# A change to a kernel

A Trainium2 kernel in Tile for eight cores. Each change is traced through the code before it is run; then its result is given, and at the end why.

## The inputs

From the reference program:

~~~python
D_MODEL = 1024
BATCH = 1
SEQ = 512
DEPTH = 1
CTX_LEN = 256
GRID_W = 64
ATTN_HEADS = 8
ATTN_KV_HEADS = 2
ATTN_GROUP = ATTN_HEADS // ATTN_KV_HEADS
HEAD_DIM = 128
ROPE_AXIS_DIM = HEAD_DIM // 2
ROPE_THETA = 10000.0
Q_BLOCK = 128
GDN_HEADS = 8
GDN_DK = 128
GDN_DV = 128
GDN_CHUNK = 64
SHORT_CONV = 3
D_FF = 2816
FFN_CONV = 3
NORM_EPS = 1e-6
ATTN_Q_W = ATTN_HEADS * HEAD_DIM
ATTN_KV_W = ATTN_KV_HEADS * HEAD_DIM
GDN_QK_W = GDN_HEADS * GDN_DK
GDN_V_W = GDN_HEADS * GDN_DV
GDN_CONV_W = 2 * GDN_QK_W + GDN_V_W
IN_SPLITS = (ATTN_KV_W, ATTN_KV_W, GDN_CONV_W, 2 * GDN_HEADS, 2 * GDN_HEADS, ATTN_Q_W, GDN_V_W, 2 * D_MODEL)
CTX_COLS = 2 * ATTN_KV_W + GDN_CONV_W + 4 * GDN_HEADS
IN_COLS = CTX_COLS + ATTN_Q_W + GDN_V_W + 2 * D_MODEL
kernel_name = 'hybrid_gqa_gdn_convffn_prefix_block'
_drawn_inputs = setup_float32
def setup_float32(seed: int = 0) -> dict:
    key = jax.random.key(0)
    ks = jax.random.split(key, 22)
    f32 = jnp.float32
    def dense(k, shape, fan_in, s=1.0):
        return s * (fan_in ** -0.5) * jax.random.normal(k, shape, f32)
    dt = jnp.exp(jax.random.uniform(ks[10], (DEPTH, 2, GDN_HEADS), f32,
                                    minval=math.log(1e-3), maxval=math.log(1e-1)))
    return {
        'x': jax.random.normal(ks[0], (BATCH, SEQ, D_MODEL), f32),
        'c': jax.random.normal(ks[1], (BATCH, D_MODEL), f32),
        'ctx': jax.random.normal(ks[2], (BATCH, CTX_LEN, D_MODEL), f32),
        'c_ctx': jax.random.normal(ks[3], (D_MODEL,), f32),
        'w_mod': dense(ks[4], (DEPTH, D_MODEL, 6 * D_MODEL), D_MODEL, 0.5),
        'b_mod': 0.02 * jax.random.normal(ks[5], (DEPTH, 6 * D_MODEL), f32),
        'w_in': dense(ks[6], (DEPTH, D_MODEL, IN_COLS), D_MODEL),
        'q_norm_w': 1.0 + 0.05 * jax.random.normal(ks[7], (DEPTH, HEAD_DIM), f32),
        'k_norm_w': 1.0 + 0.05 * jax.random.normal(ks[8], (DEPTH, HEAD_DIM), f32),
        'conv_qkv_w': dense(ks[9], (DEPTH, SHORT_CONV, GDN_CONV_W), SHORT_CONV),
        'a_log': jnp.log(jax.random.uniform(ks[11], (DEPTH, 2, GDN_HEADS), f32, minval=1.0, maxval=16.0)),
        'dt_bias': dt + jnp.log(-jnp.expm1(-dt)),
        'gdn_norm_w': 1.0 + 0.05 * jax.random.normal(ks[12], (DEPTH, GDN_DV), f32),
        'w_pa': dense(ks[13], (DEPTH, ATTN_Q_W, D_MODEL), ATTN_Q_W),
        'w_pd': dense(ks[14], (DEPTH, GDN_V_W, D_MODEL), GDN_V_W),
        'w_out': dense(ks[15], (DEPTH, D_MODEL, D_MODEL), D_MODEL),
        'w_up': dense(ks[16], (DEPTH, D_MODEL, 2 * D_FF), D_MODEL),
        'ffn_conv_w': dense(ks[17], (DEPTH, FFN_CONV, 2 * D_FF), FFN_CONV),
        'ffn_conv_b': 0.02 * jax.random.normal(ks[18], (DEPTH, 2 * D_FF), f32),
        'w_down': dense(ks[19], (DEPTH, D_FF, D_MODEL), D_FF),
        'final_norm_w': 1.0 + 0.05 * jax.random.normal(ks[20], (D_MODEL,), f32),
    }
def setup_float32(seed=0):
    import zlib
    import numpy as np
    out = dict(_drawn_inputs(seed))
    spreads = {}
    factors = {'ctx': 5.821,
     'c_ctx': 3.131,
     'b_mod': 2.933,
     'q_norm_w': 8.0,
     'k_norm_w': 8.0,
     'gdn_norm_w': 8.0,
     'ffn_conv_b': 8.0}
    for name, (base, spread) in spreads.items():
        noise = np.random.default_rng([zlib.crc32(name.encode()), seed]).standard_normal(out[name].shape)
        drawn = base * np.exp(spread * noise) if base else spread * noise
        out[name] = jnp.asarray(drawn.astype(out[name].dtype))
    for name, factor in factors.items():
        out[name] = (out[name] * factor).astype(out[name].dtype)
    return out
def setup_inputs():
    return {k: jnp.asarray(v).astype(jnp.bfloat16) for k, v in setup_float32(0).items()}
~~~

## The kernel

This version passes the check below. Parts that the changes do not touch are left out, as marked.

~~~python
import numpy as np
import ml_dtypes
import concourse.bass as bass
from concourse import mybir
BF = mybir.dt.bfloat16
F32 = mybir.dt.float32
ALU = mybir.AluOpType
ACTF = mybir.ActivationFunctionType
AX = mybir.AxisListType
GROUPS = [list(range(8))]
EPS = 1e-6
ARENA = 206 * 1024
def input_shard_spec():
    r = ("core_a", "core_b", "hbm")
    return {
        "a_log": (None, None, r),
        "dt_bias": (None, None, r),
        "w_down": (None, r, None),
    }
def _consts():
    i = np.arange(128)
    ident = np.eye(128)
# ... lines 23 to 28 left out
    for d in range(2):
        col = (i % 2) == d
        tgt = i + (1 if d == 0 else -1)
        blocks.append(ident - ((i[None, :] == tgt[:, None]) & col[:, None]))
    for d in range(2):
        for lv in range(1, 7):
            b = 1 << lv
            cols = i[((i // b) % 2) == d]
            tgt = (cols // b) + (1 if d == 0 else -1)
            blocks.append((i[:, None] == cols[None, :]).astype(np.float64) - ((i[:, None] // b) == tgt[None, :]))
    cb = np.concatenate(blocks, axis=1).astype(ml_dtypes.bfloat16)
    pair = ((i[:, None] % 64) == (i[None, :] % 64)).astype(np.float32)
# ... lines 41 to 43 left out
    cid = np.tile(np.arange(64, dtype=np.float32), rows)
# ... lines 45 to 47 left out
    C = np.stack([cos, cos], axis=2).reshape(n, 128)
    S = np.stack([-sin, sin], axis=2).reshape(n, 128)
    C = C.reshape(4, 128, 128).transpose(1, 0, 2).reshape(128, 512)
    S = S.reshape(4, 128, 128).transpose(1, 0, 2).reshape(128, 512)
    cf = np.concatenate([pair, C, S], axis=1).astype(np.float32)
    return cb, cf
class Arena:
    def __init__(self, pool, size):
        self.pool, self.size, self.used, self.peak, self.where = pool, size, [], 0, {}
    def tile(self, shape, dt, name, a, b, at=None):
        n = int(np.prod(shape[1:])) * (4 if dt == F32 else 2)
# ... lines 59 to 68 left out
        assert off + n <= self.size, (name, n, off, a, b)
        self.used.append((off, n, a, b, name))
        self.peak = max(self.peak, off + n)
        self.where[name] = off
        return self.pool.tile(list(shape), dt, name=name, offset=off)
def kernel(tc, ins, outs):
# ... lines 75 to 78 left out
    eye_d = nc.inline_tensor(np.eye(8).astype(ml_dtypes.bfloat16), name="eyeconst")
    x = ins["x"][0]
    ctx = ins["ctx"][0]
    w_in = ins["w_in"][0]
    w_mod = ins["w_mod"][0]
    w_up = ins["w_up"][0]
    out = outs[0][0]
    A = nc.scalar
    V = nc.vector
    G = nc.gpsimd
    S = nc.sync
    PE = nc.tensor
    pid = S.partition_id()
    vpid = V.partition_id()
    from contextlib import ExitStack
    with ExitStack() as es:
        sb = es.enter_context(tc.sbuf_pool(name="sb", bufs=1))
        ps = es.enter_context(tc.psum_pool(name="ps", bufs=5))
        pf = es.enter_context(tc.psum_pool(name="pf", bufs=3))
        ar = Arena(sb, ARENA)
        def T(name, shape, dt=BF, st=None, to=None, at=None):
            return ar.tile(shape, dt, name, st, st if to is None else to, at)
        NOSYNC = mybir.DependencyInfo(mybir.DependencyClass.NoSync, mybir.DependencyReason.DATA)
        phase = {"pre": None, "cur": []}
        def table(name):
            pre = A.preload_act_table_set(name)
            for i_ in phase["cur"]:
                tc.add_manual_dep(pre.ins, i_.ins.name, NOSYNC, reason="act table order")
            phase["pre"], phase["cur"] = pre, [pre]
        def act(*a, **k):
            i_ = A.activation(*a, **k)
            tc.add_manual_dep(i_.ins, phase["pre"].ins.name, NOSYNC, reason="act table order")
            phase["cur"].append(i_)
            return i_
        SILU_SET, LNEXP, EXPT = "silu_and_others", "natural_log_exp_and_others", "exp_and_others"
        epsc = {}
        def eps_col(v):
            return epsc[v][:]
        def rpow(out_, in_):
            n = in_.shape[1]
            return G.tensor_tensor(out_, in_, eps_col(-0.5)[0:in_.shape[0]].to_broadcast([in_.shape[0], n]), ALU.pow)
        def chain(*ins_):
            for a_, b_ in zip(ins_, ins_[1:]):
                tc.add_manual_dep(b_.ins, a_.ins.name, NOSYNC, reason="engine order")
        def rsqrt(out_, in_, scale, eps, st):
            src = T(f"rsq{nc.next_id()}", [128, in_.shape[1]], F32, st, st + 1)
            return V.tensor_scalar(src[:], in_, scale, eps, ALU.mult, ALU.add), rpow(out_, src[:])
        def sigmoid_tile(out_, in_, tmp):
            act(tmp, in_, ACTF.Exp, scale=-1.0)
            act(tmp, tmp, ACTF.Ln, bias=eps_col(1.0))
            act(out_, tmp, ACTF.Exp, scale=-1.0)
        def PS(shape=(128, 512), dt=F32):
            return ps.tile(list(shape), dt, name="psg", tag="psg")
        def PF(shape=(128, 512), dt=F32):
            return pf.tile(list(shape), dt, name="psf", tag="psf")
        def a2a(dst, src, stream):
            with tc.collective(replica_groups=GROUPS, shared_outs=[dst], sems=1, stream=stream) as cc:
                (rv,) = cc.sems
                inc = cc.remote_dma_broadcast_einops(dst, src, remote_sem=rv, rearrange="R p S f -> S p R f")
                cc.wait_inc(rv, inc, acquire=[dst])
        def ag(dst, src, stream):
            with tc.collective(replica_groups=GROUPS, shared_outs=[dst], sems=1, stream=stream) as cc:
                (rv,) = cc.sems
                inc = cc.remote_dma_broadcast_einops(dst, src, remote_sem=rv, repeat="R p f -> S p R f")
                cc.wait_inc(rv, inc, acquire=[dst])
        rowsc = T("rowsc", [16, 128], BF, 0)
        A.dma_start(out=rowsc[0:8, :], in_=ins["c"][0].rearrange("(a f) -> a f", f=128))
        A.dma_start(out=rowsc[8:16, :], in_=ins["c_ctx"][:].rearrange("(a f) -> a f", f=128))
        cb = T("cb", [128, 256], BF, 0, 9)
        A.dma_start(out=cb[:], in_=cb_d[:, 0:256])
        xt = [T(f"xt{i}", [128, 1024], BF, 0) for i in range(6)]
        XORD = [2, 3, 4, 5, 0, 1]
        def xload(i):
            S.dma_start(out=xt[i][:], in_=ctx[128 * i:128 * i + 128, :] if i < 2 else x[128 * i - 256:128 * i - 128, :])
        for i in XORD[:2]:
            xload(i)
        wm1 = T("wm1", [128, 8, 256], BF, 0)
        S.dma_start(out=wm1[:], in_=w_mod[:, bass.ds(pid * 256, 256)].rearrange("(k p) c -> p k c", p=128))
        rowsb = T("rowsb", [48, 128], BF, 0)
        S.dma_start(out=rowsb[:], in_=ins["b_mod"][0].rearrange("(a f) -> a f", f=128))
        rowsw = T("rowsw", [9, 128], BF, 0)
        for j in range(3):
            S.dma_start(out=rowsw[3 * j:3 * j + 3, :],
                        in_=ins["conv_qkv_w"][0][:, bass.ds(pid * 128 + 1024 * j, 128)])
        for i in XORD[2:]:
            xload(i)
        def wload(name, off, to):
            t = T(name, [128, 8, 128], BF, 0, to)
            i_ = S.dma_start(out=t[:], in_=w_in[:, bass.ds(off, 128)].rearrange("(k p) c -> p k c", p=128))
            if name != "wgk":
                held(i_)
            return t
        wgk = wload("wgk", pid * 128 + 1536, 1)
        hold = []
        def held(i_):
            if hold:
                tc.add_manual_dep(i_.ins, hold[0].ins.name, NOSYNC, reason="load order")
            else:
                hold.append(i_)
            return i_
        wdb32 = T("wdb32", [128, 8, 32], BF, 0, 1)
        held(S.dma_start(out=wdb32[:], in_=w_in[:, 3584:3616].rearrange("(k p) c -> p k c", p=128)))
        oneh = T("oneh", [128, 8], BF, 0, 1)
        held(S.dma_start(out=oneh[:], in_=eye_d[bass.ds(pid, 1), :].partition_broadcast(128)))
        al = T("al", [128, 2], BF, 0, 2)
        held(S.dma_start(out=al[:], in_=ins["a_log"][0].rearrange("a b -> (a b)").partition_broadcast(128)))
        dtb = T("dtb", [128, 2], BF, 0, 2)
        held(S.dma_start(out=dtb[:], in_=ins["dt_bias"][0].rearrange("a b -> (a b)").partition_broadcast(128)))
        wgv = wload("wgv", pid * 128 + 2560, 1)
        cm = T("cm", [128, cb_np.shape[1] - 256], BF, 0, 4)
        held(S.dma_start(out=cm[:], in_=cb_d[:, 256:cb_np.shape[1]]))
        wgq = wload("wgq", pid * 128 + 512, 4)
        wz = wload("wz", pid * 128 + 4640, 4)
        kvh = pid // 4
        waq = wload("waq", pid * 128 + 3616, 4)
        wak = wload("wak", kvh * 128, 4)
        wav = wload("wav", kvh * 128 + 256, 4)
        pairt = T("pairt", [128, 128], F32, 0, 9)
        held(S.dma_start(out=pairt[:], in_=cf_d[:, 0:128]))
        ctabt = T("ctabt", [128, 512], F32, 0, 4)
        held(S.dma_start(out=ctabt[:], in_=cf_d[:, 128:640]))
        stabt = T("stabt", [128, 512], F32, 0, 4)
        held(S.dma_start(out=stabt[:], in_=cf_d[:, 640:1152]))
        qw = T("qw", [128, 128], BF, 0, 4)
        held(S.dma_start(out=qw[:], in_=ins["q_norm_w"][0].partition_broadcast(128)))
        kw = T("kw", [128, 128], BF, 0, 4)
        held(S.dma_start(out=kw[:], in_=ins["k_norm_w"][0].partition_broadcast(128)))
        gnw = T("gnw", [128, 128], BF, 0, 4)
        held(S.dma_start(out=gnw[:], in_=ins["gdn_norm_w"][0].partition_broadcast(128)))
        xs = T("xs", [128, 512], BF, 0, 6)
        for h in range(2):
            held(S.dma_start(out=xs[64 * h:64 * h + 64, :], in_=x[bass.ds(pid * 64, 64), 512 * h:512 * h + 512]))
        wm2 = T("wm2", [128, 8, 512], BF, 0, 4)
        held(S.dma_start(out=wm2[:], in_=w_mod[:, bass.ds(pid * 512 + 2048, 512)].rearrange("(k p) c -> p k c", p=128)))
        rows2 = T("rows2", [8, 352], BF, 0, 6)
        FT = [(0, 128), (128, 128), (256, 96)]
        for gv in range(2):
            held(S.dma_start(out=rows2[4 * gv:4 * gv + 3, :], in_=ins["ffn_conv_w"][0][:, bass.ds(pid * 352 + 2816 * gv, 352)]))
            held(S.dma_start(out=rows2[4 * gv + 3:4 * gv + 4, :], in_=ins["ffn_conv_b"][0:1, bass.ds(pid * 352 + 2816 * gv, 352)]))
        fwb = T("fwb", [128, 512], BF, 0, 9)
        for h in range(2):
            held(S.dma_start(out=fwb[64 * h:64 * h + 64, :],
                        in_=ins["final_norm_w"][512 * h:512 * h + 512].partition_broadcast(64)))
        def bigload(name, src, a, b, at=None):
            t = T(name, [128, 8, 1024], BF, a, b, at)
            held(S.dma_start(out=t[:], in_=src.rearrange("(k p) c -> p k c", p=128)))
            return t
# ... lines 226 to 230 left out
        def lvmask(d, lv):
            o = 768 + (d * 6 + lv - 1) * 64
            return cm[:, o:o + 64]
# ... lines 234 to 248 left out
        def transp(out_ap, in_ap):
            PE.transpose(out_ap, in_ap, ident)
        table(LNEXP)
        c_ps = PS((128, 16), BF)
        PE.transpose(c_ps[:], rowsc[:], ident[0:16, 0:16])
        cT = T("cT", [128, 16], BF, 0, 5)
        csg = T("csg", [128, 16], F32, 0)
        sigmoid_tile(csg[:], c_ps[:], csg[:])
        cT_w = V.tensor_tensor(cT[:], csg[:], c_ps[:], ALU.mult)
        cT2 = cT[:].rearrange("p (v k) -> p v k", v=2)
        m1_ps = PF((128, 4))
        for j in range(2):
            for k in range(8):
# ... lines 262 to 265 left out
        m1a = T("m1a", [128, 8, 4], F32, 0)
        ag(m1a[:], m1s[:], "m1")
        SYNC = mybir.DependencyInfo(mybir.DependencyClass.Sync, mybir.DependencyReason.DATA)
        tc.add_manual_dep(hold[0].ins, m1s_w.ins.name, SYNC, reason="the modulation gather goes first")
        sm_ps = PF((128, 64), BF)
        PE.transpose(sm_ps[:, 0:48], rowsb[:], ident[0:48, 0:48])
        smT = T("smT", [128, 48], F32, 0, 5)
        sm_w = V.tensor_copy(smT[:], sm_ps[:, 0:48])
        cw_ps = PF((128, 16), BF)
        PE.transpose(cw_ps[:, 0:9], rowsw[:], ident[0:9, 0:9])
        cwT = T("cwT", [128, 9], F32, 0, 2)
# ... lines 277 to 285 left out
        xl_ps = [PS((128, 2, 512), BF) for _ in range(4)]
        xc_ps = [PS((128, 4, 256), BF), PF((128, 4, 256), BF)]
        vq, pq, scq = [], [], []
        for n_, i in enumerate(XORD):
            if n_ == 5:
                A.activation(sqb[:, 0:512], xt[i][:, 0:512], ACTF.Square, accum_out=ssx[:, i:i + 1])
                vq.append(V.scalar_tensor_tensor(sq[:, 0:512], xt[i][:, 512:1024], 1.0, xt[i][:, 512:1024], ALU.mult, ALU.mult, accum_out=ssh[:]))
                vq.append(V.tensor_tensor(ssx[:, i:i + 1], ssx[:, i:i + 1], ssh[:], ALU.add))
            elif n_ == 1:
                vq.insert(0, V.scalar_tensor_tensor(sq[:], xt[i][:], 1.0, xt[i][:], ALU.mult, ALU.mult, accum_out=ssx[:, i:i + 1]))
            else:
                A.activation(sqb[:], xt[i][:], ACTF.Square, accum_out=ssx[:, i:i + 1])
            v_, p_ = rsqrt(rx[:, i:i + 1], ssx[:, i:i + 1], 1.0 / 1024, EPS, 0)
            vq.append(v_)
            pq.append(p_)
            vq += scq
            if n_ == 1:
# ... lines 303 to 314 left out
        for d in range(2):
            yt_c.append(G.tensor_copy(Yt[d][:].rearrange("p l u f -> p (l u) f"), ident.unsqueeze(1).to_broadcast([128, 36, 128])))
        hT = T("hT", [128, 8, 768], BF, 0, 4)
        mod1 = T("mod1", [128, 16, 2], F32, 0)
        mod1_w = V.tensor_tensor(mod1[:], m1a[:].rearrange("p r (j v) -> p (r j) v", j=2),
# ... lines 320 to 322 left out
        for q in range(4):
            for k in (2 * q, 2 * q + 1):
                o_, i_ = hT[:, k, 256:768], xl_ps[q][:, k % 2, :]
                if q % 2 == 0:
                    V.tensor_scalar(o_, i_, mod1[:, 8 + k, 0:1], mod1[:, k, 0:1], ALU.mult, ALU.add)
                else:
                    A.activation(o_, i_, ACTF.Identity, bias=mod1[:, k, 0:1], scale=mod1[:, 8 + k, 0:1])
        for k in range(8):
            o_, i_ = hT[:, k, 0:256], xc_ps[k // 4][:, k % 4, :]
            if k < 3:
                A.activation(o_, i_, ACTF.Identity, bias=mod1[:, k, 1:2], scale=mod1[:, 8 + k, 1:2])
            else:
                ht_w = V.tensor_scalar(o_, i_, mod1[:, 8 + k, 1:2], mod1[:, k, 1:2], ALU.mult, ALU.add)
        wdb = T("wdb", [128, 8, 4], BF, 0, 1)
        wdbt = T("wdbt", [128, 8, 4, 8], BF, 0, 1)
        wdbt_w = G.tensor_tensor(wdbt[:].rearrange("p k g h -> p (k g) h"), wdb32[:].rearrange("p k (g h) -> p (k g) h", h=8),
                        oneh[:].unsqueeze(1).to_broadcast([128, 32, 8]), ALU.mult)
        with nc.allow_low_precision(reason="one-hot selection"):
            chain(ht_w, V.tensor_reduce(wdb[:], wdbt[:], AX.X, ALU.add))
        chain(*pq, wdbt_w, *yt_c)
        db_ps = PF((128, 24))
        for i in range(6):
            for k in range(8):
                PE.matmul(db_ps[:, 4 * i:4 * i + 4], hT[:, k, 128 * i:128 * i + 128], wdb[:, k, :],
                          start=(k == 0), stop=(k == 7))
        def proj_col(w, tok0, n, P=PS):
            t = P((128, n))
            for k in range(8):
                PE.matmul(t[:], w[:, k, :], hT[:, k, tok0:tok0 + n], start=(k == 0), stop=(k == 7))
            return t
        V.tensor_copy(xkl[:, 1:513], proj_col(wgk, 256, 512)[:])
# ... lines 354 to 363 left out
        for i_ in (V.tensor_copy(dtf[:], dtb[:]), V.tensor_copy(alf[:], al[:])):
            tc.add_manual_dep(i_.ins, ht_w.ins.name, NOSYNC, reason="after the modulation")
# ... lines 366 to 368 left out
        V.tensor_tensor(dan[:], dan[:], dav[:], ALU.min)
        act(sp[:], dan[:], ACTF.Exp)
        act(sp[:], sp[:], ACTF.Ln, bias=eps_col(1.0))
        V.scalar_tensor_tensor(sp[:], dav[:], 0.0, sp[:], ALU.max, ALU.add)
        act(nega[:], alf[:], ACTF.Exp)
        for d in range(2):
            V.tensor_scalar(la[:, d, :], sp[:, d, :], nega[:, d:d + 1], -1.0, ALU.mult, ALU.mult)
        lbeta = T("lbeta", [128, 2, 6], F32, 1, 2)
        act(lbeta[:], db3[:, 0:2, :], ACTF.Exp, scale=-1.0)
        act(lbeta[:], lbeta[:], ACTF.Ln, bias=eps_col(1.0))
        act(beta[:], lbeta[:], ACTF.Exp, scale=-1.0)
        HALF = [[0, 1, 2], [3, 4, 5]]
        table(EXPT)
        def conv_tok(xl, xc, j0, chunks, P=PS):
            t = P((128, len(chunks), 128))
            for n_, c in enumerate(chunks):
                src, o = (xc, c * 128) if c < 2 else (xl, (c - 2) * 128)
                for j in range(3):
                    PE.matmul(t[:, n_, :], src[:, o + j:o + j + 128], dg[:, j0 + j, :], start=(j == 0), stop=(j == 2))
            return t
        A.copy(xvl[:, 1:513], proj_col(wgv, 256, 512, PF)[:])
        A.copy(xvc[:, 1:257], proj_col(wgv, 0, 256, PF)[:])
        kraw = T("kraw", [128, 6, 128], BF, 1, 4)
        vv = T("vv", [128, 6, 128], BF, 1, 4)
# ... lines 393 to 398 left out
        def silu_conv(dst, xl, xc, j0, chunks, P=PS):
            y = conv_tok(xl, xc, j0, chunks, P)
            a, b = chunks[0], chunks[-1] + 1
            act(tnh[:, a:b, :], y[:], ACTF.Tanh)
            V.scalar_tensor_tensor(dst[:, a:b, :], tnh[:, a:b, :], 1.0, y[:], ALU.add, ALU.mult)
        for chunks in HALF:
# ... lines 405 to 420 left out
        HALF = [[0, 1, 2], [3, 4, 5]]
# ... lines 422 to 428 left out
        ecols = T("ecols", [128, 36], F32, 1, 4)
        act(ecols[:], cols[:], ACTF.Exp)
        egam = ecols[:, 0:12].rearrange("p (d c) -> p d c", d=2)
        gl = ecols[:, 12:24].rearrange("p (d c) -> p d c", d=2)
# ... lines 433 to 437 left out
        for d in range(2):
            V.tensor_tensor(lst[d][:], strict[d].unsqueeze(1).to_broadcast([128, 6, 128]),
                            la[:, d, :].unsqueeze(2).to_broadcast([128, 6, 128]), ALU.mult)
            for chunks in HALF:
                t = PS((128, 3, 128))
                a, b = chunks[0], chunks[-1] + 1
                for n_, c in enumerate(chunks):
                    PE.matmul(t[:, n_, :], lst[d][:, c, :], tri[d], start=True, stop=True)
                act(dec[d][:, a:b, :], t[:], ACTF.Exp)
                for c in chunks:
                    V.scalar_tensor_tensor(decb[d][:, c, :], dec[d][:, c, :], beta[:, d, c:c + 1], strict[1 - d], ALU.mult, ALU.mult)
        STR = [(0, 0), (1, 0), (0, 3), (1, 3)]
        def half(ap, lv, sel):
            return ap.rearrange("p (m two b) -> p m two b", two=2, b=1 << lv)[:, :, sel, :]
        def halfu(ap, lv, sel):
            return ap.rearrange("p u (m two b) -> p u m two b", two=2, b=1 << lv)[:, :, :, sel, :]
        TB = [T(f"TB{s}", [128, 2, 3, 128], BF, 2, 4) for s in range(4)]
        Tm = [TB[s][:, 0, :, :] for s in range(4)]
        TT = [TB[s][:, 1, :, :] for s in range(4)]
        def TTc(d, c):
            return TT[d + 2 * (c // 3)][:, c % 3, :]
        def both(s, lv, sc):
            ap = TB[s][:]
            b = 1 << lv
            return bass.AP(ap.tensor, ap.offset + sc * b,
                           [list(ap.ap[0]), [384 + (1 - 2 * sc) * b, 2], [2 * b, 192 // b], [1, b]])
        ATI = [T(f"ATI{s}", [128, 3, 128], BF, 2, 3) for s in range(4)]
# ... lines 465 to 472 left out
        for chunks in HALF:
            silu_conv(vv, xvl, xvc, 6, chunks, PF)
        Q = [PS((128, 2, 3, 64)) for s in range(4)]
        for lv in range(1, 7):
# ... lines 477 to 491 left out
            for s, (d, u0) in enumerate(STR):
                if lv < 6:
                    A.copy(both(s, lv, d), Q[s][:].rearrange("p w u (m b) -> p w (u m) b", b=b))
                else:
                    inv_end = A.copy(halfu(TT[s], lv, 1 - d), Q[s][:, 1, :, :].rearrange("p u (m b) -> p u m b", b=b))
        A.copy(xql[:, 1:513], proj_col(wgq, 256, 512)[:])
        for d in range(2):
            t = PS()
            for l in range(4):
                PE.matmul(t[:, 128 * l:128 * l + 128], la[:, d, 2 + l:3 + l].to_broadcast([128, 128]), tri[d],
                          start=True, stop=True)
            act(Erow[d][:], t[:], ACTF.Exp)
        qps = PS()
        for j in range(3):
            PE.matmul(qps[:], dg[:, j, :], xql[:, j:j + 512], start=(j == 0), stop=(j == 2))
        qT = T("qT", [128, 512], BF, 2, 4)
        qsg = T("qsg", [128, 512], F32, 2, 4)
        act(qsg[:], qps[:], ACTF.Tanh)
        V.scalar_tensor_tensor(qT[:], qsg[:], 1.0, qps[:], ALU.add, ALU.mult)
        rk = T("rk", [128, 6], F32, 2, 4)
# ... lines 512 to 540 left out
        for l in range(4):
            PE.matmul(t[:, l, :], khT[:, 2 + l, :], qT[:, 128 * l:128 * l + 128], start=True, stop=True)
        for d in range(2):
            V.tensor_tensor(pT[d][:].rearrange("p (l f) -> p l f", l=4), t[:], decm[d][:], ALU.mult)
        qE = [T(f"qE{d}", [128, 512], BF, 3, 4) for d in range(2)]
        for d in range(2):
            G.tensor_tensor(qE[d][:], qT[:], Erow[d][:], ALU.mult)
        UW = [T(f"UW{d}", [128, 6, 256], BF, 4) for d in range(2)]
        ORD = [[0, 1, 2, 3, 4, 5], [1, 0, 5, 4, 3, 2]]
        for pr in range(3):
            for d in range(2):
                xp = PS((128, 2, 256))
                cs = ORD[d][2 * pr:2 * pr + 2]
                for n_, c in enumerate(cs):
                    PE.matmul(xp[:, n_, 0:128], TTc(d, c), v2[:, c, :], start=True, stop=True)
                    PE.matmul(xp[:, n_, 128:256], TTc(d, c), ek[d][:, c, :], start=True, stop=True)
                for n_, c in enumerate(cs):
                    if d == 0 and pr < 2:
                        V.tensor_scalar(UW[d][:, c, :], xp[:, n_, :], brk[:, d, c:c + 1], None, ALU.mult)
                    else:
                        A.mul(UW[d][:, c, :], xp[:, n_, :], brk[:, d, c:c + 1])
        MT = [T(f"MT{d}", [128, 6, 128], BF, 4) for d in range(2)]
        st = [[None] * 6 for _ in range(2)]
        for d in range(2):
            mp = PS((128, 4, 128))
            for n_ in range(4):
                c = ORD[d][1 + n_]
                PE.matmul(mp[:, n_, :], UW[d][:, c, 128:256], kd[d][:, c, :], start=True, stop=True)
            for n_ in range(4):
                c = ORD[d][1 + n_]
                V.scalar_tensor_tensor(MT[d][:, c, :], ident, gl[:, d, c:c + 1], mp[:, n_, :], ALU.mult, ALU.subtract)
        for step in range(5):
            for d in range(2):
                c = ORD[d][step]
                sp_ = PS((128, 128))
                PE.matmul(sp_[:], kd[d][:, c, :], UW[d][:, c, 0:128], start=True, stop=(step == 0))
                if step > 0:
                    PE.matmul(sp_[:], MT[d][:, c, :], st[d][step][:], start=False, stop=True)
                s_new = T(f"st{d}_{step + 1}", [128, 128], BF, 4)
                if d == 0:
                    V.tensor_copy(s_new[:], sp_[:])
                else:
                    A.copy(s_new[:], sp_[:])
                st[d][step + 1] = s_new
        Qp = [T(f"Qp{d}", [128, 512], BF, 4) for d in range(2)]
        for d in range(2):
            qp = PS()
            for l in range(4):
                PE.matmul(qp[:, 128 * l:128 * l + 128], UW[d][:, 2 + l, 128:256], pT[d][:, 128 * l:128 * l + 128], start=True, stop=True)
            V.tensor_tensor(Qp[d][:], qE[d][:], qp[:], ALU.subtract)
        op = PS((128, 4, 128))
        for l in range(4):
            c = 2 + l
            for d in range(2):
                PE.matmul(op[:, l, :], pT[d][:, 128 * l:128 * l + 128], UW[d][:, c, 0:128], start=(d == 0), stop=False)
            for d in range(2):
                PE.matmul(op[:, l, :], Qp[d][:, 128 * l:128 * l + 128], st[d][ORD[d].index(c)][:], start=False, stop=(d == 1))
        def proj_tok(w, i, po):
            for k in range(8):
                PE.matmul(po, hT[:, k, 128 * i:128 * i + 128], w[:, k, :], start=(k == 0), stop=(k == 7))
        wgate = [bigload(f"wgate{g}", w_in[:, 5664 + 1024 * g:6688 + 1024 * g], 1, 4) for g in range(2)]
        wpa = bigload("wpa", ins["w_pa"][0], 3, 6)
        wpd = bigload("wpd", ins["w_pd"][0], 4, 6)
        fa = T("fa", [128, 4, 128], F32, 3, 5)
        fb = T("fb", [128, 4, 128], F32, 3, 5)
        fc = T("fc", [128, 4, 128], F32, 3, 5)
        flat = lambda t: t[:].rearrange("p a b -> p (a b)")
        def rms_scaled(po, n, xn, w, mul, name):
            ss = T(name + "ss", [128, n], F32, 3, 5)
            r = T(name + "r", [128, n], F32, 3, 5)
            for a in range(n):
                A.activation(sqa[:, 0:128], po[:, a, :], ACTF.Square, accum_out=ss[:, a:a + 1])
            rsqrt(r[:], ss[:], 1.0 / mul, 128 * EPS / mul, 3)
            for a in range(n):
                V.scalar_tensor_tensor(xn[:, a, :], po[:, a, :], r[:, a:a + 1], w[:], ALU.mult, ALU.mult)
        def rope(xn, a_, b_, o_):
            G.tensor_tensor(a_[:], xn[:], ctab.rearrange("p (l f) -> p l f", l=4), ALU.mult)
            for h in range(2):
                V.tensor_tensor(b_[:].rearrange("p l (a h f) -> p (l a) h f", a=2, h=2)[:, :, h, :],
                                xn[:].rearrange("p l (a h f) -> p (l a) h f", a=2, h=2)[:, :, 1 - h, :],
                                stab.rearrange("p (l a h f) -> p (l a) h f", l=4, a=2, h=2)[:, :, h, :], ALU.mult)
            V.tensor_tensor(o_[:], a_[:], b_[:], ALU.add)
        gz = T("gz", [128, 4, 128], BF, 3, 6)
        zp = PF((128, 4, 128))
        for l in range(4):
            proj_tok(wz, 2 + l, zp[:, l, :])
        act(fa[:], zp[:], ACTF.Tanh, scale=0.5)
        V.scalar_tensor_tensor(fa[:], fa[:], 1.0, zp[:], ALU.add, ALU.mult)
        G.tensor_tensor(gz[:], fa[:], gnw[:].unsqueeze(1).to_broadcast([128, 4, 128]), ALU.mult)
        av = T("av", [128, 6, 128], BF, 3, 5)
        for g in range(2):
            vp = PF((128, 3, 128))
            for n_ in range(3):
                proj_tok(wav, 3 * g + n_, vp[:, n_, :])
            A.copy(av[:, 3 * g:3 * g + 3, :], vp[:])
        qpz = PF((128, 4, 128))
        for l in range(4):
            proj_tok(waq, 2 + l, qpz[:, l, :])
        rms_scaled(qpz, 4, fb, qw, 1.0, "aq")
        qr = T("aqo", [128, 4, 128], BF, 3, 5)
        rope(fb, fa, fc, qr)
        kps = PF((128, 4, 128))
        for l in range(4):
            proj_tok(wak, 2 + l, kps[:, l, :])
        tp = PF((128, 4, 128), BF)
        for l in range(4):
            transp(tp[:, l, :], qr[:, l, :])
        aqT = T("aqT", [128, 4, 128], BF, 3, 5)
        V.tensor_copy(aqT[:], tp[:])
        kn = T("kn", [128, 4, 128], F32, 3, 5)
        rms_scaled(kps, 4, kn, kw, 128.0, "ak")
        kr = T("ako", [128, 4, 128], BF, 3, 5)
        rope(kn, fa, fc, kr)
        kcp = PF((128, 2, 128))
        for l in range(2):
            proj_tok(wak, l, kcp[:, l, :])
        akT = T("akT", [128, 6, 128], BF, 3, 5)
        tp = PF((128, 4, 128), BF)
        for l in range(4):
            transp(tp[:, l, :], kr[:, l, :])
        V.tensor_copy(akT[:, 2:6, :], tp[:])
        kcr = T("kcr", [128, 2, 128], BF, 3, 5)
        rms_scaled(kcp, 2, kcr, kw, 128.0, "akc")
        tp = PF((128, 2, 128), BF)
        for l in range(2):
            transp(tp[:, l, :], kcr[:, l, :])
        V.tensor_copy(akT[:, 0:2, :], tp[:])
        hsT = T("hsT", [128, 8, 64], BF, 3, 5)
        V.tensor_copy(hsT[:], hT[:, :, bass.ds(vpid * 64 + 256, 64)])
        def half_mm(po, lhs, w):
            for k in range(8):
                for h in range(2):
                    PE.matmul(po[64 * h:64 * h + 64, :], lhs(k), w[:, k, 512 * h:512 * h + 512], start=(k == 0), stop=(k == 7))
        gt_ = []
        for g in range(2):
            t = PF()
            half_mm(t, lambda k: hsT[:, k, :], wgate[g])
            gt = T(f"gt{g}", [128, 512], F32, 3, 6)
            act(gt[:], t[:], ACTF.Tanh, scale=0.5)
            gt_.append(gt)
        m2_ps = PF((128, 4))
        for j in range(4):
            for k in range(8):
                mm = PE.matmul(m2_ps[:, j:j + 1], wm2[:, k, 128 * j:128 * j + 128], cT[:, k:k + 1], start=(k == 0), stop=(k == 7))
                if j + k == 0:
                    tc.add_manual_dep(mm.ins, inv_end.ins.name, NOSYNC, reason="after the inversion")
        m2s = T("m2s", [128, 4], F32, 3, 5)
        m2s_w = V.tensor_copy(m2s[:], m2_ps[:])
        m2a = T("m2a", [128, 8, 4], F32, 3, 5)
        ag(m2a[:], m2s[:], "m2")
        wo = T("wo", [128, 8, 1024], BF, 5, 6, ar.where["wgate0"])
        wo_l = S.dma_start(out=wo[:], in_=ins["w_out"][0].rearrange("(k p) c -> p k c", p=128))
        tc.add_manual_dep(wo_l.ins, m2s_w.ins.name, SYNC, reason="the gather goes first")
        wup = []
        for gv in range(2):
            t = T(f"wup{gv}", [128, 8, 352], BF, 5, 7, ar.where["wgate1"] + 5632 * gv)
            S.dma_start(out=t[:], in_=w_up[:, bass.ds(pid * 352 + 2816 * gv, 352)].rearrange("(k p) c -> p k c", p=128))
            wup.append(t)
        wdn = T("wdn", [128, 3, 1024], BF, 5, 8)
        wd = ins["w_down"][0]
        S.dma_start(out=wdn[:, 0:2, :], in_=wd[0:256, :].rearrange("(k p) c -> p k c", p=128))
        S.dma_start(out=wdn[0:96, 2, :], in_=wd[256:352, :])
        mod2 = T("mod2", [128, 32], F32, 3, 8)
        V.tensor_tensor(mod2[:], m2a[:].rearrange("p r j -> p (r j)"), smT[:, 16:48], ALU.add)
        V.tensor_scalar(mod2[:, 16:24], mod2[:, 16:24], 1.0, None, ALU.add)
        modb = T("modb", [128, 8], BF, 3, 5)
        V.tensor_copy(modb[:], mod2[:, 0:8])
        gb = T("gb", [128, 1024], BF, 4, 6)
        for h in range(2):
            gbp = PF()
            for j in range(4):
                PE.matmul(gbp[:, 128 * j:128 * j + 128], modb[:, 4 * h + j:4 * h + j + 1].to_broadcast([128, 128]), ident,
                          start=True, stop=True)
            A.mul(gb[:, 512 * h:512 * h + 512], gbp[:], 0.5)
        PTt = T("PTt", [128, 6, 512], BF, 3, 5)
        akf = akT[:].rearrange("p c f -> p (c f)")
        pms = [T(f"pm{l}", [128, 768], BF, 3, 5) for l in range(2)]
        for l in range(4):
            nm2 = T(f"nm2{l}", [128, 2], F32, 3, 5)
            nm = T(f"nm{l}", [128, 1], F32, 3, 5)
            sm2 = T(f"sm2{l}", [128, 2], F32, 3, 5)
            sm = T(f"sm{l}", [128, 1], F32, 3, 5)
            pm = pms[l % 2]
            scs = []
            for g in range(2):
                sc_ = PS((128, 384))
                PE.matmul(sc_[:], aqT[:, l, :], akf[:, 384 * g:384 * g + 384], start=True, stop=True)
                V.tensor_reduce(nm2[:, g:g + 1], sc_[:], AX.X, ALU.max)
                scs.append(sc_)
            V.tensor_reduce(nm[:], nm2[:], AX.X, ALU.max, negate=True)
            for g in range(2):
                act(pm[:, 384 * g:384 * g + 384], scs[g][:], ACTF.Exp, bias=nm[:], accum_out=sm2[:, g:g + 1])
            V.tensor_reduce(sm[:], sm2[:], AX.X, ALU.add)
            V.reciprocal(sm[:], sm[:])
            V.tensor_scalar(pm[:], pm[:], sm[:], None, ALU.mult)
            tp = PF((128, 6, 128), BF)
            for c in range(6):
                transp(tp[:, c, :], pm[:, 128 * c:128 * c + 128])
            if l % 2 == 0:
                A.copy(PTt[:, :, 128 * l:128 * l + 128], tp[:])
            else:
                V.tensor_copy(PTt[:, :, 128 * l:128 * l + 128], tp[:])
        aop = PF()
        for c in range(6):
            PE.matmul(aop[:], av[:, c, :], PTt[:, c, :], start=(c == 0), stop=(c == 5))
        aoT = T("aoT", [128, 512], BF, 3, 5)
        A.copy(aoT[:], aop[:])
        aall = T("aall", [128, 8, 64], BF, 3, 6)
        a2a(aall[:], aoT[:].rearrange("p (s f) -> p s f", s=8), "att")
        for k in range(8):
            (V if k < 5 else G).tensor_tensor(wo[:, k, :], wo[:, k, :], gb[:], ALU.mult)
        def pair_rstd(src, name, stg):
            s_ = T(name + "s", [128, 1], F32, stg)
            r_ = T(name + "r", [128, 1], F32, stg)
            A.activation(sqa[:, 0:512], src, ACTF.Square, accum_out=s_[:])
            pp = PS((128, 1))
            PE.matmul(pp[:], pair, s_[:], start=True, stop=True)
            rsqrt(r_[:], pp[:], 1.0 / 1024, EPS, stg)
            return r_
        yap = PF()
        half_mm(yap, lambda k: aall[:, k, :], wpa)
        ya = T("ya", [128, 512], F32, 4, 6)
        V.scalar_tensor_tensor(ya[:], gt_[0][:], 1.0, yap[:], ALU.add, ALU.mult)
        sso = T("sso", [128, 4], F32, 5)
        fo = T("fo", [128, 4], F32, 5)
        for l in range(4):
            A.activation(sqa[:, 0:128], op[:, l, :], ACTF.Square, accum_out=sso[:, l:l + 1])
        V.tensor_tensor(fo[:], sso[:], e3[:], ALU.add)
        V.tensor_scalar(fo[:], fo[:], 4.0 / 128, None, ALU.mult)
        rpow(fo[:], fo[:])
        go = T("go", [128, 4, 128], BF, 5)
        for l in range(4):
            V.scalar_tensor_tensor(go[:, l, :], op[:, l, :], fo[:, l:l + 1], gz[:, l, :], ALU.mult, ALU.mult)
        tp = PS((128, 4, 128), BF)
        for l in range(4):
            transp(tp[:, l, :], go[:, l, :])
        goT = T("goT", [128, 512], BF, 5)
        V.tensor_copy(goT[:], tp[:].rearrange("p a b -> p (a b)"))
        gall = T("gall", [128, 8, 64], BF, 5, 6)
        a2a(gall[:], goT[:].rearrange("p (s f) -> p s f", s=8), "gdn")
        ydp = PS()
        half_mm(ydp, lambda k: gall[:, k, :], wpd)
        yd = T("yd", [128, 512], F32, 6)
        V.scalar_tensor_tensor(yd[:], gt_[1][:], 1.0, ydp[:], ALU.add, ALU.mult)
        yy = T("yy", [128, 512], BF, 6)
        V.tensor_tensor(yy[:], yd[:], ya[:], ALU.add)
        tp = PS((128, 4, 128), BF)
        for j in range(4):
            transp(tp[:, j, :], yy[:, 128 * j:128 * j + 128])
        yT = T("yT", [128, 4, 128], BF, 6)
        V.tensor_copy(yT[:], tp[:])
        wop = PS()
        for h in range(2):
            PE.matmul(wop[64 * h:64 * h + 64, :], ident[:, 64 * h:64 * h + 64], xs[:], start=True, stop=False)
        for k in range(8):
            for h in range(2):
                PE.matmul(wop[64 * h:64 * h + 64, :], yT[:, k % 4, 64 * (k // 4):64 * (k // 4) + 64],
                          wo[:, k, 512 * h:512 * h + 512], start=False, stop=(k == 7))
        r1 = pair_rstd(wop[:], "x1r", 6)
        x1n = T("x1n", [128, 512], BF, 6)
# ... lines 801 to 804 left out
        for g in range(2):
# ... lines 806 to 809 left out
            for h in range(2):
                for n_ in range(2):
# ... lines 812 to 814 left out
                    else:
                        act(h2s[:, m, :], tp[:, n_, 64 * h:64 * h + 64], ACTF.Identity, bias=mod2[:, 8 + m:9 + m], scale=mod2[:, 16 + m:17 + m])
        V.tensor_copy(x1h[:], wop[:])
        V.tensor_tensor(x1l[:], wop[:], x1h[:], ALU.subtract)
        h2 = [T(f"h2{g}", [128, 8, 256], BF, 7) for g in range(2)]
        for g in range(2):
            ag(h2[g][:], h2s[:, 4 * g:4 * g + 4, :].rearrange("p k t -> p (k t)"), f"h2{g}")
        h2v = [h2[g][:].rearrange("p r (k t) -> p k r t", k=4) for g in range(2)]
        sm2_ps = PF((128, 24), BF)
        smT2 = T("smT2", [128, 24], F32, 5, 7)
        for a, (o, n) in enumerate(FT):
# ... lines 826 to 829 left out
        for a, (o, n) in enumerate(FT):
            cv = []
            for gv in range(2):
                up = PS()
                for k in range(8):
                    PE.matmul(up[0:n, :], wup[gv][:, k, o:o + n], h2v[k // 4][:, k % 4, :, :], start=(k == 0), stop=(k == 7))
                r0 = a * 8 + gv * 4
                w_ = lambda j: smT2[0:n, r0 + j:r0 + j + 1]
                t = T(f"cv{gv}{a}", [128, 512], F32, 7)
                A.activation(t[0:n, :], up[0:n, :], ACTF.Identity, bias=w_(3), scale=w_(1))
                V.scalar_tensor_tensor(t[0:n, 1:512], up[0:n, 0:511], w_(0), t[0:n, 1:512], ALU.mult, ALU.add)
                V.scalar_tensor_tensor(t[0:n, 0:511], up[0:n, 1:512], w_(2), t[0:n, 0:511], ALU.mult, ALU.add)
                cv.append(t)
            sg = T(f"sg{a}", [128, 512], F32, 7)
            act(sg[0:n, :], cv[0][0:n, :], ACTF.Silu)
            V.tensor_tensor(actT[0:n, a, :], sg[0:n, :], cv[1][0:n, :], ALU.mult)
        dsts, dps = [], [[], []]
        msl = [[2 * pc, 2 * pc + 1, 4 + 2 * pc, 5 + 2 * pc] for pc in range(2)]
        for pc in range(2):
            for q in range(4):
                dps[pc].append(PS() if pc == 0 or q == 3 else PF())
        for a, (o, n) in enumerate(FT):
            for pc in range(2):
                for q, m in enumerate(msl[pc]):
                    PE.matmul(dps[pc][q][:], wdn[0:n, a, 128 * m:128 * m + 128], actT[0:n, a, :], start=(a == 0), stop=(a == 2))
        for pc in range(2):
            src = T(f"fs{pc}", [128, 8, 4, 64], BF, 8)
# ... lines 857 to 864 left out
            a2a(dst[:].rearrange("p r m t -> p r (m t)"), src[:].rearrange("p r m t -> p r (m t)"), f"rs{pc}")
            dsts.append(dst)
        fin = PS()
        for pc in range(2):
# ... lines 869 to 879 left out
        of = T("of", [128, 512], BF, 9)
# ... lines 881 to 883 left out
        for h in range(2):
            ag(oall[64 * h:64 * h + 64, :, :], of[64 * h:64 * h + 64, :], f"out{h}")
        for h in range(2):
            S.dma_start(out=ov[h], in_=oall[64 * h:64 * h + 64, :, :])
~~~

## The check

Each version is built for the chip and then run in the instruction-level simulator with its race detector on. The run must end, and the outputs must be finite and agree with the reference within bounds. A version can fail by a data race, a semaphore race, a deadlock, NaN or inf, wrong values, a read of memory that it has not written, or a refusal by the build. The simulator fills memory that was never written with NaN and refuses most reads of bytes that still belong to an earlier tile. Tile gives a tile its slot at its first write; tiles of one tag take their slots in the order in which the code first writes them, while other ready work may be reordered; a deadlock over slots is found when the kernel is built.

## Change 1, to the kernel above

~~~diff
--- before.py
+++ after.py
@@ -633,38 +633,6 @@
             for n_ in range(3):
                 proj_tok(wav, 3 * g + n_, vp[:, n_, :])
             A.copy(av[:, 3 * g:3 * g + 3, :], vp[:])
-        qpz = PF((128, 4, 128))
-        for l in range(4):
-            proj_tok(waq, 2 + l, qpz[:, l, :])
-        rms_scaled(qpz, 4, fb, qw, 1.0, "aq")
-        qr = T("aqo", [128, 4, 128], BF, 3, 5)
-        rope(fb, fa, fc, qr)
-        kps = PF((128, 4, 128))
-        for l in range(4):
-            proj_tok(wak, 2 + l, kps[:, l, :])
-        tp = PF((128, 4, 128), BF)
-        for l in range(4):
-            transp(tp[:, l, :], qr[:, l, :])
-        aqT = T("aqT", [128, 4, 128], BF, 3, 5)
-        V.tensor_copy(aqT[:], tp[:])
-        kn = T("kn", [128, 4, 128], F32, 3, 5)
-        rms_scaled(kps, 4, kn, kw, 128.0, "ak")
-        kr = T("ako", [128, 4, 128], BF, 3, 5)
-        rope(kn, fa, fc, kr)
-        kcp = PF((128, 2, 128))
-        for l in range(2):
-            proj_tok(wak, l, kcp[:, l, :])
-        akT = T("akT", [128, 6, 128], BF, 3, 5)
-        tp = PF((128, 4, 128), BF)
-        for l in range(4):
-            transp(tp[:, l, :], kr[:, l, :])
-        V.tensor_copy(akT[:, 2:6, :], tp[:])
-        kcr = T("kcr", [128, 2, 128], BF, 3, 5)
-        rms_scaled(kcp, 2, kcr, kw, 128.0, "akc")
-        tp = PF((128, 2, 128), BF)
-        for l in range(2):
-            transp(tp[:, l, :], kcr[:, l, :])
-        V.tensor_copy(akT[:, 0:2, :], tp[:])
         hsT = T("hsT", [128, 8, 64], BF, 3, 5)
         V.tensor_copy(hsT[:], hT[:, :, bass.ds(vpid * 64 + 256, 64)])
         def half_mm(po, lhs, w):
@@ -681,9 +649,7 @@
         m2_ps = PF((128, 4))
         for j in range(4):
             for k in range(8):
-                mm = PE.matmul(m2_ps[:, j:j + 1], wm2[:, k, 128 * j:128 * j + 128], cT[:, k:k + 1], start=(k == 0), stop=(k == 7))
-                if j + k == 0:
-                    tc.add_manual_dep(mm.ins, inv_end.ins.name, NOSYNC, reason="after the inversion")
+                PE.matmul(m2_ps[:, j:j + 1], wm2[:, k, 128 * j:128 * j + 128], cT[:, k:k + 1], start=(k == 0), stop=(k == 7))
         m2s = T("m2s", [128, 4], F32, 3, 5)
         m2s_w = V.tensor_copy(m2s[:], m2_ps[:])
         m2a = T("m2a", [128, 8, 4], F32, 3, 5)
@@ -698,8 +664,40 @@
             wup.append(t)
         wdn = T("wdn", [128, 3, 1024], BF, 5, 8)
         wd = ins["w_down"][0]
-        S.dma_start(out=wdn[:, 0:2, :], in_=wd[0:256, :].rearrange("(k p) c -> p k c", p=128))
+        wdn_l = S.dma_start(out=wdn[:, 0:2, :], in_=wd[0:256, :].rearrange("(k p) c -> p k c", p=128))
         S.dma_start(out=wdn[0:96, 2, :], in_=wd[256:352, :])
+        qpz = PF((128, 4, 128))
+        for l in range(4):
+            proj_tok(waq, 2 + l, qpz[:, l, :])
+        rms_scaled(qpz, 4, fb, qw, 1.0, "aq")
+        qr = T("aqo", [128, 4, 128], BF, 3, 5)
+        rope(fb, fa, fc, qr)
+        kps = PF((128, 4, 128))
+        for l in range(4):
+            proj_tok(wak, 2 + l, kps[:, l, :])
+        tp = PF((128, 4, 128), BF)
+        for l in range(4):
+            transp(tp[:, l, :], qr[:, l, :])
+        aqT = T("aqT", [128, 4, 128], BF, 3, 5)
+        V.tensor_copy(aqT[:], tp[:])
+        kn = T("kn", [128, 4, 128], F32, 3, 5)
+        rms_scaled(kps, 4, kn, kw, 128.0, "ak")
+        kr = T("ako", [128, 4, 128], BF, 3, 5)
+        rope(kn, fa, fc, kr)
+        kcp = PF((128, 2, 128))
+        for l in range(2):
+            proj_tok(wak, l, kcp[:, l, :])
+        akT = T("akT", [128, 6, 128], BF, 3, 5)
+        tp = PF((128, 4, 128), BF)
+        for l in range(4):
+            transp(tp[:, l, :], kr[:, l, :])
+        V.tensor_copy(akT[:, 2:6, :], tp[:])
+        kcr = T("kcr", [128, 2, 128], BF, 3, 5)
+        rms_scaled(kcp, 2, kcr, kw, 128.0, "akc")
+        tp = PF((128, 2, 128), BF)
+        for l in range(2):
+            transp(tp[:, l, :], kcr[:, l, :])
+        V.tensor_copy(akT[:, 0:2, :], tp[:])
         mod2 = T("mod2", [128, 32], F32, 3, 8)
         V.tensor_tensor(mod2[:], m2a[:].rearrange("p r j -> p (r j)"), smT[:, 16:48], ALU.add)
         V.tensor_scalar(mod2[:, 16:24], mod2[:, 16:24], 1.0, None, ALU.add)
~~~

### Trace

1. Hunks in order.
 - Hunk 1 removes the attention q/k block after the `av` copies: PF tiles `qpz`, `kps`, `kcp` and three `tp`; SBUF `aqo`, `aqT`, `kn`, `ako`, `akT`, `kcr`; scratch `fa`, `fb`, `fc`, `sqa`.
 - Hunk 2 drops the NoSync edge from the first m2 matmul to `inv_end`, and the name `mm` there.
 - Hunk 3 names the first `wdn` load `wdn_l` and puts the removed block after both `wdn` loads, before `mod2`.

2. Are the moved lines the same, and are their names bound? The block is textually equal. It reads `waq`, `wak`, `qw`, `kw`, `hT`, `fa`, `fb`, `fc`, all bound above. Its products are first read later: `akf = akT[:]...` and `PE.matmul(sc_[:], aqT[:, l, :], ...)` follow `gb`. `hsT`, the gates, m2 and the loads between read none of them. The rebinding of `tp` is harmless, since every later use assigns it again. `wdn_l` has no reader.

3. Does the PF ring (3 slots) close into a cycle? New order, counted as if the slots went round in rotation: zp=0, vp0=1, vp1=2, gate0=0, gate1=1, m2_ps=2, qpz=0, kps=1, tp=2, kcp=0, tp=1, tp=2, gbp=0, gbp=1.
 - First trip: gate0 waits for `zp`'s readers, the Tanh and the `scalar_tensor_tensor`. `qpz` then waits for gate0's Tanh into `gt0`.
 - Middle: the aq `tp` takes m2_ps's slot, freed by `V.tensor_copy(m2s[:], m2_ps[:])`. `kcp` takes qpz's slot, freed by the aq `rms_scaled`, which feeds `qr` and precedes that `tp`.
 - Last: the second `tp` needs `kps` released by the "ak" rms, whose result it transposes. In this rotation the third needs the aq `tp` copied to `aqT`. The `gbp` tiles need `kcp` and the second `tp` released, both read earlier in the code.
 Every wait points back to work written before it.

4. Can m2 now run too early without the `inv_end` edge? That edge was order only; the data are `wm2` and `cT`, whose RAW dependencies Tile tracks. `m2_ps` cannot take a slot before the gate tiles, since one tag is first written in code order. Eight-matmul groups on columns 0 to 3 run one after another, each opened by `start=(k == 0)`; the PSUM page's zero region clears bits, not data, so finished columns keep their sums.

5. Does the gather or the load order change in a harmful way? `wo_l` still carries the SYNC edge on `m2s_w`. `wo` lies on `wgate0` and `wup` on `wgate1`; their last readers are the two `half_mm` calls, still above. The wup pair ends at 5632+5632=11264 of 16384 bytes. The moved block reads neither gate weight.

6. `wdn` has life 5 to 8 and no fixed place, so the arena may lay its 3*1024*2=6144 bytes on a tile whose life ends at 4: `hT`, `waq`, `wak`, `qw`, `kw`, `ctabt`, `stabt`. The moved block reads these after the `wdn` load in code. Is a weight overwritten first? Tile's release of a tile depends on all its accessors, so an overlapping `wdn` write would wait until the `kcp` matmuls, or the last rms or rope reader, are done.
 Does that wait form a cycle? The block needs only loads issued before it, and nothing in it reads `wdn`, `wo` or `wup`. Later sync-queue work is the final output. No cycle appears; the cost is a later `wdn` load, first used by the down projection.

7. Does the arena still fit? The same tiles with the same lives are requested, with `wo`, `wup` and `wdn` now placed before about 7 KiB of moved tiles (1024+1024+2048+1024+1536+512 bytes plus the small statistics). `wo` and `wup` keep their stated places. Tiles of life 3 to 5 avoid `wdn`. The placement loop is left out, so the total cannot be formed; the volume itself does not grow.

8. Scratch and tables: `fa` is written by gz, then by rope twice; the order is unchanged and tracked. The gate Tanh calls use `act` under the EXPT table, as before; no table switch lies between. Moved `Square` activations go without `act`, unchanged. `rope` on GpSimd reads only SBUF (`xn`, `ctab`), so the rule that GpSimd cannot touch PSUM holds. `hsT` needs only `hT`.

9. Weighing: no changed operand, no missing producer, no slot cycle. The riskiest new access is the block's read of `hT`/`waq` after the `wdn` load in code, closed by Tile's release depending on every accessor. What remains is fragmentation in the unseen placement. The forecast is that the version should pass, as a reorder that hides the m2 gather behind attention work.

Verdict before the run: it passes the check (chance of passing: 80 in 100).

### Result

The version deadlocked.

~~~text
concourse.bass_interp.DeadlockException: Deadlock detected!
Tile rsq1442_1443 (needed by I-1444, InstTensorScalarPtr from kernel.py::125) is waiting for a slot of tag 'offset=896 bytes=32 bufs=1 align_bytes=32' of pool 'sb' (bufs=1); live tiles on the bytes of that tag's free slots: wdn_1340.
Tile rsq1484_1485 (needed by I-1486, InstTensorScalarPtr from kernel.py::125) is waiting for a slot of tag 'offset=928 bytes=32 bufs=1 align_bytes=32' of pool 'sb' (bufs=1); live tiles on the bytes of that tag's free slots: wdn_1340.
If tiles on the same bytes must be live at the same time, give one of them other bytes, for example with offset= or a larger ring window.
Core 0, ins I-1445, InstTensorTensor from kernel.py::119 deadlocked waiting for instruction I-1444, InstTensorScalarPtr from kernel.py::125 to complete in instruction I-1445
Core 0, ins I-1446, InstTensorScalarPtr from kernel.py::615 deadlocked waiting for instruction I-1445, InstTensorTensor from kernel.py::119 to complete in instruction I-1446
Core 0, ins I-1447, InstTensorScalarPtr from kernel.py::615 deadlocked waiting for instruction I-1445, InstTensorTensor from kernel.py::119 to complete in instruction I-1447
Core 0, ins I-1447, InstTensorScalarPtr from kernel.py::615 deadlocked waiting for instruction I-1446, InstTensorScalarPtr from kernel.py::615 to start in instruction I-1447
Core 0, ins I-1448, InstTensorScalarPtr from kernel.py::615 deadlocked waiting for instruction I-1446, InstTensorScalarPtr from kernel.py::615 to start in instruction I-1448
Core 0, ins I-1449, InstTensorScal
~~~

## Trying a fix

The message stalls `rsq1442_1443` and `rsq1484_1485` (bytes 896 and 928) behind live `wdn_1340`. They are scratch of `rsqrt`, whose `V.tensor_scalar` is line 125; the pow at 119 and the readers at 615 follow. The message is cut in I-1449. `rms_scaled` passes 3, so `st + 1` gives life 3 to 4, disjoint from `wdn`'s 5 to 8, and the arena may overlay them. Change 1 puts the block behind the `wdn` loads. Overlapping tiles keep first-write order, so the scratch waits for the down projection, which needs the attention result that needs the scratch. Repair: life 3 to 5 in `rms_scaled`, like `ss` and `r`, for all three calls. Moving the loads would undo part of the change. `pair_rstd` asks for 6 to 7 in its `x1r` call, which meets `wdn`'s life, and stays.

~~~diff
--- before.py
+++ after.py
@@ -121,6 +121,6 @@
             for a_, b_ in zip(ins_, ins_[1:]):
                 tc.add_manual_dep(b_.ins, a_.ins.name, NOSYNC, reason="engine order")
-        def rsqrt(out_, in_, scale, eps, st):
-            src = T(f"rsq{nc.next_id()}", [128, in_.shape[1]], F32, st, st + 1)
+        def rsqrt(out_, in_, scale, eps, st, to=None):
+            src = T(f"rsq{nc.next_id()}", [128, in_.shape[1]], F32, st, st + 1 if to is None else to)
             return V.tensor_scalar(src[:], in_, scale, eps, ALU.mult, ALU.add), rpow(out_, src[:])
         def sigmoid_tile(out_, in_, tmp):
@@ -611,5 +611,5 @@
             for a in range(n):
                 A.activation(sqa[:, 0:128], po[:, a, :], ACTF.Square, accum_out=ss[:, a:a + 1])
-            rsqrt(r[:], ss[:], 1.0 / mul, 128 * EPS / mul, 3)
+            rsqrt(r[:], ss[:], 1.0 / mul, 128 * EPS / mul, 3, 5)
             for a in range(n):
                 V.scalar_tensor_tensor(xn[:, a, :], po[:, a, :], r[:, a:a + 1], w[:], ALU.mult, ALU.mult)
~~~

With life 3 to 5 the scratch shares stage 5 with `wdn`, so the arena likely keeps them apart, as it did for `ss`. No other printed tile first written after `wdn` ends its life before 5. The new risk is placement: three slots of 32 bytes last one stage longer and may shift later tiles in the left-out search. A second hidden wait behind the early `wdn` load is possible but seems unlikely. Chance of passing: 84 in 100.

The patched version passed the check.

The patched version passed, so a life of 3 to 5 for the scratch of `rms_scaled` removes the deadlock; it was not run on a chip. That the arena keeps lives meeting at stage 5 apart rests on its left-out placement, as the forecast's "likely" admits. The patch cures the fault for the check and keeps the whole change. It gives up the reuse of those bytes by tiles whose life begins at stage 5, `wdn` among them. Putting both `wdn` loads below the block should also mend it.

## Why change 1 failed

The rule that decides the case is that of tiles placed by offset which overlap, Tile keeps the first writes in program order, each waiting for the last use of the tiles written earlier on its bytes. The declared lives do not change that order. Where the code writes the tile of the later life first, the other tile waits for its last use, and that is a deadlock when that use needs the waiting tile, as the down projection needs the scratch here. Before the change, all the attention q/k work stood ahead of `wdn` in the code, so a `wdn` load onto scratch bytes had only to wait for finished scratch.

On a chip. The build stops while the instructions are being ordered, so no program exists and nothing reaches a chip.

The trace in hindsight. Step 7 went wrong: "Tiles of life 3 to 5 avoid `wdn`." That is true of `ss`, `r`, `kn` and the rest, but the `rsq` tiles inside `rms_scaled` went unnoticed among the "small statistics", and their life ended at 4.

Step 6 tested only one direction: `wdn` laid over older tiles, whose release it would await. Its "No cycle appears" rested on "nothing in it reads `wdn`". The block need not read `wdn`; it only has to allocate on its bytes. The printed lives show the danger; the offsets were not needed to see it.

`wo` and `wup` are no such hazard: they sit inside `wgate0` and `wgate1`, whose lives 1 to 4 keep a 3-to-4 tile off those bytes. Step 1's list of the block's tiles leaves out the `rsq` tiles, and step 9's "no slot cycle" is false because of them: the cycle lies in the slots of pool `sb`, while step 3 had followed only the PF ring. Steps 2, 4, 5 and 8 hold on the printed code, and so does step 3's finding of no cycle in the PF ring.

To carry over. When a block moves past the first write of a tile with a later declared stage, list every tile the block first writes, those inside helpers included, and look for a life that ends before that tile's begins. Such a tile may be laid on the same bytes and then waits for that tile's last use; if that use depends on the block, the two must not share bytes.
